# A change to a kernel

A Trainium2 kernel in Tile. Each change is traced through the code before it is run; then its result is given, and at the end why.

## The inputs

From the reference program:

~~~python
D_MODEL = 2048
BATCH = 1
SEQ = 256
DEPTH = 1
GRID_W = 64
WIN_H = 8
WIN_W = 16
Q_BLOCK = 128
HEAD_DIM = 128
NA_WIDTH = D_MODEL // 2
NA_HEADS = NA_WIDTH // HEAD_DIM
SSM_WIDTH = D_MODEL // 4
SSM_CH = 16
SSM_GROUPS = SSM_WIDTH // SSM_CH
SSM_STATE = 64
MEM_WIDTH = D_MODEL // 4
MEM_HEADS = 4
MEM_HEAD_DIM = MEM_WIDTH // MEM_HEADS
N_MEM = 256
MIX_WIDTH = NA_WIDTH + SSM_WIDTH + MEM_WIDTH
IN_WIDTH = 3 * NA_WIDTH + SSM_WIDTH + MEM_WIDTH
D_FF = 4 * D_MODEL
EPS = 1e-6
DT_MIN = 1e-3
DT_MAX = 1e-1
LAM_RE_MAX = -1e-4
kernel_name = "hybrid_natten_s5_memory_block"
_first_inputs = setup_inputs
_narrow_inputs = setup_inputs
~~~

The reference program's inputs, by name, type and shape:

~~~text
x: float32 [1, 256, 2048]
mem: float32 [1, 256, 2048]
norm_mix_pre: float32 [1, 2048]
w_in: float32 [1, 2048, 4096]
na_rpb: float32 [1, 8, 15, 31]
ssm_lam_re: float32 [1, 2, 32, 64]
ssm_lam_im: float32 [1, 2, 32, 64]
ssm_log_dt: float32 [1, 2, 32]
ssm_b_re: float32 [1, 2, 32, 64, 16]
ssm_b_im: float32 [1, 2, 32, 64, 16]
ssm_c_re: float32 [1, 2, 32, 16, 64]
ssm_c_im: float32 [1, 2, 32, 16, 64]
ssm_d: float32 [1, 32, 16]
w_glu: float32 [1, 512, 512]
b_glu: float32 [1, 512]
mem_norm: float32 [1, 2048]
w_mem_kv: float32 [1, 2048, 1024]
out_norm_na: float32 [1, 1024]
out_norm_ssm: float32 [1, 512]
out_norm_mem: float32 [1, 512]
w_out: float32 [1, 2048, 2048]
norm_mix_post: float32 [1, 2048]
norm_mlp_pre: float32 [1, 2048]
w_ff1: float32 [1, 2048, 8192]
w_ff2: float32 [1, 8192, 2048]
norm_mlp_post: float32 [1, 2048]
~~~

## The kernel

This version passes the check below. Parts that the changes do not touch are left out, as marked.

~~~python
import math
from contextlib import ExitStack
import numpy as np
import concourse.bass as bass
import concourse.tile as tile
from concourse import mybir
from concourse._compat import with_exitstack
from concourse.masks import make_identity
F32 = mybir.dt.float32
F32R = mybir.dt.float32r
I32 = mybir.dt.int32
AF = mybir.ActivationFunctionType
# ... lines 13 to 16 left out
D = 2048
KT = D // 128
# ... lines 19 to 23 left out
MEMH = 4
EPS = 1e-6
LAM_RE_MAX = -1e-4
SCALE = 128 ** -0.5
MASKED = -3.0e38
# ... lines 29 to 35 stand in the diff
    def k_outer(m, cols, rows=KT):
        for k in range(rows):
            p.extend((m, k, c) for c in cols)
    def out_outer(m, cols, ks):
# ... lines 40 to 46 stand in the diff
            out_outer("w_in", (h, 8 + h), range(KT))
    out_outer("w_out", range(16), range(12, 16))
    for o in range(0, 16, 2):
        if o == 2 * GLU_AT:
            out_outer("w_glu", range(4), range(4))
        out_outer("w_out", (o, o + 1), range(8))
    out_outer("w_out", range(16), range(8, 12))
    for h in range(2):
        b = HALF * h
        if h == 0:
            k_outer("w_ff1", range(b, b + G1))
            out_outer("w_ff1", range(b + G1, b + HALF), range(KT))
        else:
            out_outer("w_ff1", range(b, b + HALF), range(KT))
        for o in range(4):
            for k in range(b, b + HALF):
                p.extend(("w_ff2", k, c) for c in range(4 * o, 4 * o + 4))
# ... lines 64 to 73 left out
def hybrid_kernel(ctx: ExitStack, tc: tile.TileContext, A: dict, out: bass.AP, dbg=None):
    nc = tc.nc
    ctx.enter_context(tc.manual_schedule())
    mult, add, sub = ALU.mult, ALU.add, ALU.subtract
    V, G, ACT, PE = nc.vector, nc.gpsimd, nc.scalar, nc.tensor
    const = ctx.enter_context(tc.tile_pool(name="const", bufs=1))
    wpool = ctx.enter_context(tc.tile_pool(name="wpool", bufs=3))
    small = ctx.enter_context(tc.tile_pool(name="small", bufs=4))
    ps = ctx.enter_context(tc.tile_pool(name="ps", bufs=1, space=PSUM))
    def acc():
        return ps.tile([128, 512], F32, name="acc", tag="acc", bufs=4)
    def att():
        return ps.tile([128, 512], F32, name="att", tag="att", bufs=2)
    def big():
        return ps.tile([128, 1024], F32, name="big", tag="big", bufs=1)
    def tt(eng, o, a, b, op):
        eng.tensor_tensor(o, a, b, op=op)
    def stt(o, a, s, b, op0, op1):
        V.scalar_tensor_tensor(o, a, s, b, op0=op0, op1=op1)
    def ts(o, a, s1, op0, s2=None, op1=None, eng=None):
        if op1 is None:
            (eng or V).tensor_scalar(o, a, s1, None, op0=op0)
        else:
            (eng or V).tensor_scalar(o, a, s1, s2, op0=op0, op1=op1)
    def act(o, i, f=AF.Copy, **kw):
        ACT.activation(o, i, f, **kw)
    def split(h, l, src, g):
        act(h, src, AF.Copy, scale=g)
        stt(l, src, g, h.bitcast(F32), mult, sub)
    vecs = const.tile([128, NV], F32, name="vecs")
    ACT.dma_start(vecs, A["vecs"])
    lam = const.tile([128, 3, 32], F32, name="lam")
    ACT.dma_start(lam, A["lam"])
    ident = const.tile([128, 128], F32, name="ident")
# ... lines 108 to 142 stand in the diff
        cur, pos = -1, CH
        nd = nv = 0
    def w_dma(upto):
        while W.nd <= min(upto, NCHUNK - 1):
            c = W.nd
            for f in before_dma.pop(c, ()):
                f()
            W.raw[c] = wpool.tile([128, CH * 128], F32, name="wraw", tag="wraw", bufs=3)
            nc.sync.dma_start(W.raw[c], wsrc[c])
            W.nd += 1
    def w_conv(upto):
        while W.nv <= min(upto, NCHUNK - 1):
            c = W.nv
            w_dma(c)
            for f in before_conv.pop(c, ()):
                f()
            h = wpool.tile([128, CH * 128], F32R, name="wh", tag="wh", bufs=3)
            l = wpool.tile([128, CH * 128], F32R, name="wl", tag="wl", bufs=3)
# ... lines 161 to 169 stand in the diff
    def take(n):
        if W.pos == CH:
            if W.cur >= 0:
                del W.con[W.cur]
            W.cur += 1
# ... lines 175 to 181 stand in the diff
        return h[:, a:b], l[:, a:b]
    def mm3(o, wh, wl, xh, xl, start, stop):
        PE.matmul(o, wh, xh, start=start, stop=False, skip_group_check=True)
        PE.matmul(o, wh, xl, start=False, stop=False, skip_group_check=True)
        PE.matmul(o, wl, xh, start=False, stop=stop, skip_group_check=True)
    def mm_tok(o, fh, fl, wh, wl, start, stop):
        PE.matmul(o, fh, wh, start=start, stop=False, skip_group_check=True)
        PE.matmul(o, fh, wl, start=False, stop=False, skip_group_check=True)
        PE.matmul(o, fl, wh, start=False, stop=stop, skip_group_check=True)
    def rms(srcs, inv, name, bank=att, bcast=True):
        p = bank()
        for t in range(2):
            for i, s in enumerate(srcs):
                PE.matmul(p[:, t:t + 1], s[:, t * 128:(t + 1) * 128], ones[:, 0:1], start=(i == 0),
                          stop=(i == len(srcs) - 1), skip_group_check=True)
# ... lines 197 to 211 stand in the diff
            try:
# ... lines 213 to 226 stand in the diff
    a2 = A2.enter_context(tc.tile_pool(name="a2", bufs=1, side="right"))
    xH = a1.tile([128, KT, 256], F32R, name="xH", tag="x16", bufs=2)
    xL = a1.tile([128, KT, 256], F32R, name="xL", tag="x16", bufs=2)
    xst, mst = {}, {}
    sums = {}
    def stage_in(store, src, k0, k1):
        q = k0 // 4
        if q not in store:
            store[q] = a1.tile([128, 4, 256], F32, name="xst", tag="xst", bufs=2)
# ... lines 236 to 242 stand in the diff
        act(q, src, AF.Square, **kw)
        tt(G, sums[name], sums[name], q, add)
    def x_prep(k):
        src = xst[k // 4][:, k % 4, :]
        split(xH[:, k, :], xL[:, k, :], src, col(V_PRE, k))
        sumsq("x", src)
    memS = {}
    def m_prep(k):
        src = mst[k // 4][:, k % 4, :]
        m = a1.tile([128, 2, 256], F32R, name="memS", tag="asb", bufs=4)
        memS[k] = m
        split(m[:, 0, :], m[:, 1, :], src, col(V_MEM, k))
        sumsq("m", src)
    for k0, k1 in ((0, 1), (1, 2), (2, 4), (4, 8), (8, 12), (12, 16)):
        before_dma.setdefault(k0, []).append(lambda k0=k0, k1=k1: stage_in(xst, A["xT"], k0, k1))
    for k0 in range(0, 16, 4):
        before_dma.setdefault(14 + k0, []).append(lambda k0=k0: stage_in(mst, A["memT"], k0, k0 + 4))
    for k in range(KT):
        before_conv.setdefault(k, []).append(lambda k=k: x_prep(k))
        before_conv.setdefault(16 + k, []).append(lambda k=k: m_prep(k))
    n32 = [0]
    def t32(name):
        return const.tile([128, 32], F32, name=name)
    lr, th, r2, lbr, lbi, cfr, cfi = (t32(n) for n in ("lr", "th", "r2", "lbr", "lbi", "cfr", "cfi"))
    pw = const.tile([128, 7, 2, 32], F32, name="pw")
    def s32(name):
        return small.tile([128, 32], F32, name=name, tag=name, bufs=1)
    def exp32(o, x):
        t, n, r, p = s32("et"), s32("en"), s32("er"), s32("ep")
        ni = small.tile([128, 32], I32, name="eni", tag="eni", bufs=1)
        ts(t, x, -87.0, ALU.max, 88.0, ALU.min)
        ts(n, t, 1.4426950408889634, mult, 12582912.0, add)
        ts(n, n, -12582912.0, add)
        stt(r, n, -0.693359375, t, mult, add)
        stt(r, n, 2.12194440054690583e-4, r, mult, add)
        ts(p, r, 1.0 / 5040, mult)
        for c in (1.0 / 720, 1.0 / 120, 1.0 / 24, 1.0 / 6, 0.5, 1.0):
            stt(p, p, c, r, add, mult)
        ts(n, n, 127.0, add, 8388608.0, mult)
        V.tensor_copy(ni, n)
        stt(o, p, 1.0, ni.bitcast(F32), add, mult)
    def lam_task():
# ... lines 285 to 326 stand in the diff
        pc, psn = c, s
        for l in range(7):
            a, b = pw[:, l, 0, :], pw[:, l, 1, :]
            tt(V, t, psn, psn, mult)
# ... lines 331 to 338 stand in the diff
        tt(V, t, li, li, mult)
        tt(V, den, den, t, add)
        V.reciprocal(den, den)
        ts(r, lbr, -1.0, add)
        tt(V, a, r, lr, mult)
        tt(V, b, lbi, li, mult)
        tt(V, a, a, b, add)
        tt(V, cfr, a, den, mult)
        tt(V, a, lbi, lr, mult)
# ... lines 348 to 354 stand in the diff
    def load_b(ut):
        bpad[ut] = a2.tile([128, 2, 2, 4, 32], F32, name="bpad", tag="bpad", bufs=1)
        nc.sync.dma_start(bpad[ut], A["b"][:, ut])
    def load_c(ut):
# ... lines 359 to 364 stand in the diff
        load_b(ut)
        w = W1[ut] = a2.tile([128, 2, 2, 4, 64], F32, name="W1", tag="W1", bufs=1)
        b = bpad[ut]
        for d in range(2):
            ob = w[:, d, :, :, 32:64] if d == 0 else w[:, d, :, :, 0:32]
            ol = w[:, d, :, :, 0:32] if d == 0 else w[:, d, :, :, 32:64]
            t = a2.tile([128, 2, 4, 32], F32, name="pt", tag="pt", bufs=1)
            for (o, s, r_, i_) in ((ob, b[:, d], cfr, cfi), (ol, ob, lbr, lbi)):
                tt(V, t, s, bc4(i_, d, ut)[:, None].to_broadcast([128, 2, 4, 32]), mult)
# ... lines 374 to 380 stand in the diff
            for c in range(2):
                for h in range(2):
# ... lines 383 to 389 stand in the diff
        cc = CC[ut] = a2.tile([128, 2, 2, 2, 4, 32], F32, name="CC", tag="CC", bufs=1)
        for d in range(2):
            C, L = cc[:, d, 0], cc[:, d, 1]
            G.tensor_copy(C[:, 0], c[:, d, 0])
            ts(C[:, 1], c[:, d, 1], -1.0, mult, 0.0, add, eng=G)
            t = a2.tile([128, 2, 4, 32], F32, name="pt2", tag="pt2", bufs=1)
            tt(G, t, C, bc4(lbi, d, ut)[:, None].to_broadcast([128, 2, 4, 32]), mult)
# ... lines 397 to 403 stand in the diff
        p = att()
        w, cc = W1[ut], CC[ut]
        for d in range(2):
            for q in range(4):
                b = (32, 64) if d == 0 else (0, 32)
                for c in range(2):
                    PE.matmul(p[32 * q:32 * q + 32, d * 32:d * 32 + 32], w[:, d, c, q, b[0]:b[1]],
                              cc[:, d, 0, c, q, :], start=(c == 0), stop=(c == 1), skip_group_check=True,
                              tile_position=(0, 32 * q))
        for q in range(4):
            r = slice(32 * q, 32 * q + 32)
            act(BD[r, :, r], p[r, 0:64].rearrange("p (a b) -> p a b", a=2))
        stt(BD, ident[:, None, :].to_broadcast([128, 2, 128]), col(V_D, ut), BD, mult, add)
    def table(ut, d):
        T = TAB[ut, d] = a2.tile([128, 2, 4, 128], F32, name="tab", tag="tab", bufs=2)
        t = a2.tile([128, 2, 4, 64], F32, name="tabt", tag="tabt", bufs=1)
        G.memset(T[:, 0, :, 0:1], 1.0)
        G.memset(T[:, 1, :, 0:1], 0.0)
        for l in range(7):
            k = 1 << l
            def p(c):
                return pw[:, l, c, idx(ut, d)][:, None, :, None].to_broadcast([128, 2, 4, k])
            E, O = T[:, :, :, 0:k], T[:, :, :, k:2 * k]
            tt(G, t[:, :, :, 0:k], E, p(1), mult)
# ... lines 428 to 436 stand in the diff
        X = big()
        X5 = X.rearrange("p (h c s m) -> p h c s m", h=2, c=2, s=2)
        for c in range(2):
            for q in range(4):
                h = 64 * (q % 2)
                PE.matmul(X5[:, q % 2, c, q // 2, :], W1T[ut][h:h + 64, d, c, q // 2, :], U2[h:h + 64, 2 * ut + q // 2, :],
                          start=True, stop=True, skip_group_check=True)
        T = TAB[ut, d]
        AB = a2.tile([128, 2, 2, 512], F32, name="AB", tag="AB", bufs=2)
        a, b = AB[:, 0], AB[:, 1]
        a4 = a.rearrange("p c (q m) -> p c q m", q=4)
        b4 = b.rearrange("p c (q m) -> p c q m", q=4)
        for c in range(2):
            Xc = X5[:, :, c].rearrange("p h s m -> p s h m")
            tt(V, a4[:, c].rearrange("p (s h) m -> p s h m", s=2), Xc,
# ... lines 452 to 461 stand in the diff
                z = a[:, c, q * 128:(q + 1) * 128]
                if d:
# ... lines 464 to 483 stand in the diff
                      stop=False, skip_group_check=True)
        for i in range(2):
            for d in range(2):
                lam_c = (d == 0) == (i == 0)
# ... lines 488 to 491 left out
                                  CC[ut][:, d, 1 if lam_c else 0, c, q, :], HH[ut, d][:, c, q, h0:h0 + n],
                                  start=False, stop=(d == 1 and c == 1), skip_group_check=True,
                                  tile_position=(0, 32 * q))
        y = a2.tile([128, 256], F32, name="gy", tag="gy", bufs=1)
# ... lines 496 to 529 stand in the diff
        yHL["L"] = a2.tile([128, 4, 256], F32R, name="yL", tag="AB", bufs=2)
        half = const.tile([128, 1], F32, name="half")
# ... lines 532 to 540 stand in the diff
                      skip_group_check=True)
        P = a1.tile([128, 2, 256], F32, name="P", tag="asb", bufs=4)
        Pf = P.rearrange("p a b -> p (a b)")
        if bias is None:
            ts(Pf, p, -SCALE, mult)
        else:
            stt(Pf, p, -SCALE, bias.rearrange("p a b -> p (a b)"), mult, sub)
        mn = small.tile([128, 2], F32, name="mn", tag="mn")
        sm = small.tile([128, 2], F32, name="sm", tag="sm")
        V.tensor_reduce(mn, P, axis=AX.X, op=ALU.min)
        for t in range(2):
            act(P[:, t, :], P[:, t, :], AF.Exp, bias=mn[:, t:t + 1], scale=-1.0, accum_out=sm[:, t:t + 1])
# ... lines 553 to 559 stand in the diff
                PE.transpose(p[:, kt * 256 + t * 128:kt * 256 + (t + 1) * 128], P[:, t, kt * 128:(kt + 1) * 128],
# ... lines 561 to 567 stand in the diff
                      skip_group_check=True)
        if gcol is None:
            act(hl, p[:, 0:256])
# ... lines 571 to 582 stand in the diff
    def g0out(o):
# ... lines 584 to 601 stand in the diff
                s = uT[32 * q:32 * q + 32, :, i * 128:(i + 1) * 128]
                if i:
                    act(o, s)
# ... lines 605 to 656 stand in the diff
        biasT[h] = a1.tile([128, 2, 256], F32, name="bias", tag="xst", bufs=2)
        nc.sync.dma_start(biasT[h], A["bias"][h])
    for g in range(2):
        pv2 = [acc(), acc()]
        for k in range(KT):
            wh, wl = take(4)
            for t in range(2):
                s = slice(t * 128, (t + 1) * 128)
                mm_tok(pv2[t], xH[:, k, s], xL[:, k, s], wh, wl, start=(k == 0), stop=(k == KT - 1))
        vt = a1.tile([128, 2, 512], F32, name="v", tag="v", bufs=2)
        for t in range(2):
            act(vt[:, t, :], pv2[t], AF.Copy, scale=rsX[:, t:t + 1])
        for h in range(4 * g, 4 * g + 4):
            load_bias(h)
            pp = acc()
            for j in range(2):
                for k in range(KT):
# ... lines 674 to 698 stand in the diff
        pp = acc()
        for j in range(2):
            for k in range(4):
                wh, wl = take(1)
                mm3(pp[:, j * 256:(j + 1) * 256], wh, wl, mixm[:, 0, k, :], mixm[:, 1, k, :], start=(k == 0),
                    stop=(k == 3))
        tt(V, acc1[:, o:o + 2, :], pp.rearrange("p (a b) -> p a b", a=2),
           st_rx["mo"][:, None, :].to_broadcast([128, 2, 256]), mult)
    drain(nf)
    mixs = {}
    def glu():
# ... lines 710 to 716 left out
        def fin():
            hb = const.tile([128, 4], F32, name="hb")
            ts(hb, vecs[:, V_BGLU:V_BGLU + 4], 0.5, mult)
            g4 = const.tile([128, 4], F32, name="g4")
            ts(g4, vecs[:, V_SSM:V_SSM + 4], 0.25, mult)
            for o in range(4):
                t = a2.tile([128, 256], F32, name="gt", tag="gt", bufs=1)
                act(t, pz[o // 2][:, (o % 2) * 256:(o % 2) * 256 + 256], AF.Tanh, bias=hb[:, o:o + 1], scale=0.5)
# ... lines 725 to 742 stand in the diff
            drain(st)
            gl = glu()
        pp = acc()
        for j in range(2):
            for k in range(8):
                wh, wl = take(1)
                mm3(pp[:, j * 256:(j + 1) * 256], wh, wl, mixn[:, 0, k, :], mixn[:, 1, k, :], start=(k == 0),
                    stop=(k == 7))
        t = a1.tile([128, 2, 256], F32, name="wt", tag="asb", bufs=4)
# ... lines 752 to 757 stand in the diff
        pp = acc()
        for j in range(2):
            for k in range(4):
                wh, wl = take(1)
# ... lines 762 to 767 left out
        else:
            q = a1.tile([128, 2, 256], F32, name="sq2", tag="asb", bufs=4)
            act(q, a, AF.Square)
            if o < 14:
                tt(G, s2, s2, q, add)
            else:
                last.append(q)
        for j in range(2):
            if o < 14:
                act(acc1[:, o + j, :], acc1[:, o + j, :], AF.Copy, scale=col(V_POST, o + j))
# ... lines 778 to 780 left out
    x1 = bp.tile([128, KT, 256], F32, name="x1")
    for k in range(0, KT, 4):
        nc.sync.dma_start(x1[:, k:k + 4, :], A["xT"][:, k:k + 4, :])
    hH = bp.tile([128, KT, 256], F32R, name="hH")
    hL = bp.tile([128, KT, 256], F32R, name="hL")
    q = last[0]
    r1, b1 = run(rms([s2[:, 0, :], s2[:, 1, :], q[:, 0, :], q[:, 1, :]], 1.0 / D, "r1"))
    for j in (14, 15):
        act(acc1[:, j, :], acc1[:, j, :], AF.Copy, scale=col(V_POST, j))
# ... lines 790 to 798 left out
    pg = [acc() for _ in range(4)] + [att(), att()] + [big()]
    def g1out(o):
        return (pg[o // 2] if o < 12 else pg[6])[:, (o % 2) * 256:(o % 2) * 256 + 256]
    for k in range(KT):
        if 0 < k < KT - 2:
            h_prep(k + 2)
        for o in range(G1):
            wh, wl = take(1)
            mm3(g1out(o), wh, wl, hH[:, k, :], hL[:, k, :], start=(k == 0 and o % 2 == 0), stop=(k == KT - 1))
# ... lines 808 to 815 left out
    def load_g3(o):
        g3t[o] = cp.tile([128, 512], F32, name="g3", tag="g3", bufs=2)
        nc.sync.dma_start(g3t[o], A["g3"][:, o * 512:(o + 1) * 512].to_broadcast([128, 512]))
    fs = small.tile([128, 2, 4], F32, name="fs", bufs=1)
    def f_evac(src, o):
# ... lines 821 to 823 left out
        tt(V, f, r, r, mult)
        act(pair2(fH, o), r, AF.Square)
        tt(V, pair2(fL, o), f, pair2(fH, o).bitcast(F32), sub)
    def g1_evac():
# ... lines 828 to 834 stand in the diff
            if k == 0:
                act(s3, x1[:, 0, :], AF.Square)
            else:
                q = cp.tile([128, 256], F32, name="sq3", tag="sq3", bufs=1)
                act(q, x1[:, k, :], AF.Square)
                tt(G, s3, s3, q, add)
            if k % 2 == 1:
                p = att()
                for t in range(2):
                    for j in range(2):
# ... lines 845 to 861 stand in the diff
                    wh, wl = take(1)
                    mm3(pp[:, j * 256:(j + 1) * 256], wh, wl, hH[:, k, :], hL[:, k, :], start=(k == 0),
                        stop=(k == KT - 1))
            f_evac(pp, o)
        if half == 0:
            drain(xt)
        for o in range(4):
# ... lines 869 to 877 left out
            for t in range(2):
                if half == 0:
                    act(facc[:, t, c], po[t])
                else:
# ... lines 882 to 884 left out
                    if o < 3:
                        tt(G, facc[:, t, c], facc[:, t, c], g3t[o][:, :], mult)
# ... lines 887 to 889 left out
    rt = st_rx["r2"]
    r22, r24, v, r = (small.tile([128, 2], F32, name=n, bufs=1) for n in ("r22", "r24", "fv", "fr2"))
    tt(V, r22, rt, rt, mult)
    tt(V, r24, r22, r22, mult)
# ... lines 894 to 900 stand in the diff
        tt(V, facc[:, t, c], facc[:, t, c], g3t[o][:, :], mult)
    for t in range(2):
        for o in range(4):
            c = slice(o * 512, (o + 1) * 512)
            stt(facc[:, t, c], facc[:, t, c], r[:, t:t + 1], x1t[:, t, c], mult, add)
# ... lines 906 to 911 left out
def arrange(inputs):
    I = {k: np.asarray(v) for k, v in inputs.items()}
    f = lambda n: I[n][0]
    def fmajor(a):
        return np.ascontiguousarray(a.T.reshape(KT, 128, a.shape[0]).transpose(1, 0, 2))
    def cols(v):
        return v.reshape(-1, 128).T
    A = {}
    A["w"] = stream({n: f(n) for n in ("w_in", "w_mem_kv", "w_glu", "w_out", "w_ff1", "w_ff2")})
    A["xT"] = fmajor(I["x"][0][PERM])
    A["memT"] = fmajor(I["mem"][0])
    A["vecs"] = np.ascontiguousarray(np.concatenate(
        [cols(f(n)) for n in ("norm_mix_pre", "mem_norm", "out_norm_na", "out_norm_ssm", "out_norm_mem",
                              "norm_mix_post", "norm_mlp_pre", "b_glu")] + [cols(f("ssm_d").reshape(-1))], axis=1))
# ... lines 926 to 953 left out
def kernel(**inputs):
    import concourse.bacc as bacc
    from concourse.bass_utils import run_bass_kernel_spmd
# ... lines 957 to 966 left out
~~~

## The check

Each version is built for the chip and then run in the instruction-level simulator with its race detector on. The run must end, and the outputs must be finite and agree with the reference within bounds. A version can fail by a data race, a semaphore race, a deadlock, NaN or inf, wrong values, a read of memory that it has not written, or a refusal by the build. The simulator fills memory that was never written with NaN and refuses most reads of bytes that still belong to an earlier tile. Tile gives a tile its slot at its first write; tiles of one tag take their slots in the order in which the code first writes them, while other ready work may be reordered; a deadlock over slots is found when the kernel is built.

## Change 1, to the kernel above

~~~diff
--- before.py
+++ after.py
@@ -29,7 +29,7 @@
 CH = 8
 G1 = 14
 HALF = DFF // 2 // 128
-GLU_AT = 5
+GLU_AT = 4
 V_PRE, V_MEM, V_NA, V_SSM, V_MO, V_POST, V_MLP, V_BGLU, V_D, NV = 0, 16, 32, 40, 44, 48, 64, 80, 84, 88
 def plan():
     p = []
@@ -40,7 +40,10 @@
         for c in cols:
             p.extend((m, k, c) for k in ks)
     k_outer("w_in", list(range(24, 28)) + list(range(28, 32)))
-    k_outer("w_mem_kv", range(8))
+    k_outer("w_mem_kv", range(8), KT - 2)
+    for cols in (range(4), range(4, 8)):
+        for k in range(KT - 2, KT):
+            p.extend(("w_mem_kv", k, c) for c in cols)
     for g in range(2):
         k_outer("w_in", range(16 + 4 * g, 20 + 4 * g))
         for h in range(4 * g, 4 * g + 4):
@@ -108,35 +111,49 @@
     make_identity(nc, ident)
     ones = const.tile([128, 2], F32, name="ones")
     G.memset(ones, 1.0)
-    mhalf = const.tile([128, 2], F32, name="mhalf")
-    G.memset(mhalf, -0.5)
     def col(base, i=0):
         return vecs[:, base + i:base + i + 1]
     tasks = []
-    credit = [0.0]
-    TICK = 2650.0
-    def spawn(gen, first=False):
-        tasks.insert(0, gen) if first else tasks.append(gen)
+    room = [0.0, 0.0]
+    TICK, CAP = 2600.0, 5000.0
+    def dv(n, k=1):
+        return k * (100 + 1.04 * n)
+    def pl(n, k=1):
+        return k * (130 + 2.25 * n)
+    def spawn(gen, pri=1):
+        i = sum(1 for t in tasks if t[0] <= pri)
+        tasks.insert(i, (pri, gen))
         return gen
-    def step(g):
+    def live(gen):
+        return any(t[1] is gen for t in tasks)
+    def step(gen):
         try:
-            credit[0] -= next(g) or 0.0
+            c = next(gen) or ()
+            d, p, e = (tuple(c) + (0, 0, 0))[:3]
+            room[0] += e - d
+            room[1] += e - p
         except StopIteration:
-            tasks.remove(g)
-    def tick(conv):
-        credit[0] = min(credit[0] + TICK - conv, 4000.0)
-        for g in list(tasks):
-            if credit[0] <= 0:
+            tasks[:] = [t for t in tasks if t[1] is not gen]
+    def tick(d, p):
+        room[0] = min(room[0] + TICK - d, CAP)
+        room[1] = min(room[1] + TICK - p, CAP)
+        for _, g in list(tasks):
+            if room[0] <= 0 or room[1] <= 0:
                 break
             step(g)
     def drain(g):
-        while g in tasks:
-            step(g)
+        while live(g):
+            for _, t in list(tasks):
+                step(t)
+    def wait_for(g):
+        while live(g):
+            yield ()
     wsrc = A["w"]
     NCHUNK = wsrc.shape[0]
     AHEAD, PREF = 2, 3
     before_dma, before_conv = {}, {}
-    on_pool = set(range(24, 104, 4))
+    pool_share = [False]
+    on_pool = {}
     class W:
         raw = {}
         con = {}
@@ -161,9 +178,10 @@
             r = W.raw.pop(c)
             n = CH * 128
             cuts = [0, 256, n] if c == 0 else [0, n]
+            on_pool[c] = pool_share[0] and room[1] > 2300.0 and room[0] < 3000.0
             for a, b in zip(cuts, cuts[1:]):
                 act(h[:, a:b], r[:, a:b])
-                tt(G if c in on_pool else V, l[:, a:b], r[:, a:b], h[:, a:b].bitcast(F32), sub)
+                tt(G if on_pool[c] else V, l[:, a:b], r[:, a:b], h[:, a:b].bitcast(F32), sub)
             W.con[c] = (h, l)
             W.nv += 1
             w_dma(c + PREF)
@@ -175,7 +193,7 @@
             W.pos = 0
             w_conv(W.cur + AHEAD)
             if W.cur > 0:
-                tick(0.0 if W.cur + AHEAD in on_pool else 1262.0)
+                tick(0.0 if on_pool.get(W.cur + AHEAD) else 1200.0, 2400.0 if on_pool.get(W.cur + AHEAD) else 0.0)
         h, l = W.con[W.cur]
         a, b = W.pos * 128, (W.pos + n) * 128
         W.pos += n
@@ -197,15 +215,17 @@
         v = small.tile([128, 2], F32, name="rv", tag="rv")
         ts(v, p[:, 0:2], inv, mult, EPS, add)
         r = const.tile([128, 2], F32, name="rs_" + name)
-        newton(r, v)
-        yield 1000
+        rsqrt(r, v)
+        yield 2200, 0, 400
         if not bcast:
             return r, None
-        b = const.tile([128, 256], F32, name="rb_" + name, tag="rb", bufs=4)
+        yield ()
+        b = const.tile([128, 256], F32, name="rb_" + name, tag="rb", bufs=3)
         for t in range(2):
             PE.matmul(p[:, 256 + t * 128:256 + (t + 1) * 128], r[:, t:t + 1].to_broadcast([128, 128]), ident,
                       start=True, stop=True, skip_group_check=True)
         act(b, p[:, 256:512])
+        yield 0, 0, 400
         return r, b
     def run(g):
         while True:
@@ -213,14 +233,17 @@
                 next(g)
             except StopIteration as e:
                 return e.value
-    def newton(r, v):
+    def rsqrt(r, v):
+        h = small.tile([128, 2], I32, name="rh", tag="rh")
         y = small.tile([128, 2], F32, name="ry", tag="ry")
         t = small.tile([128, 2], F32, name="rt", tag="rt")
-        tt(G, y, v, mhalf, ALU.pow)
-        tt(V, t, y, y, mult)
-        tt(V, t, t, v, mult)
-        ts(t, t, -0.5, mult, 1.5, add)
-        tt(V, r, y, t, mult)
+        ts(h, v.bitcast(I32), 1, ALU.logical_shift_right)
+        ts(y.bitcast(I32), h, -1.0, mult, 1597463007.0, add)
+        for i in range(4):
+            tt(V, t, y, y, mult)
+            tt(V, t, t, v, mult)
+            ts(t, t, -0.5, mult, 1.5, add)
+            tt(V, r if i == 3 else y, y, t, mult)
     A1 = ExitStack()
     A2 = ExitStack()
     a1 = A1.enter_context(tc.tile_pool(name="a1", bufs=1, side="left"))
@@ -236,7 +259,7 @@
         nc.sync.dma_start(store[q][:, k0 - 4 * q:k1 - 4 * q, :], src[:, k0:k1, :])
     def sumsq(name, src, eng=None, **kw):
         if name not in sums:
-            sums[name] = a1.tile([128, 256], F32, name="sum_" + name, tag="sums", bufs=3)
+            sums[name] = a1.tile([128, 256], F32, name="sum_" + name, tag="sums", bufs=2)
             act(sums[name], src, AF.Square, **kw)
             return
         q = a1.tile([128, 256], F32, name="sq", tag="sq", bufs=2)
@@ -285,42 +308,47 @@
         LR, LI, LD = lam[:, 0, :], lam[:, 1, :], lam[:, 2, :]
         dt, mag = s32("dt"), s32("mag")
         exp32(dt, LD)
-        yield 3500
+        yield 2500,
         ts(lr, LR, LAM_RE_MAX, ALU.min)
         tt(V, mag, lr, dt, mult)
         exp32(mag, mag)
-        yield 3500
+        yield 2800,
         tt(V, th, LI, dt, mult)
         k, r, y, sn, cs = s32("k"), s32("r"), s32("y"), s32("sn"), s32("cs")
-        ts(k, th, 1.0 / (2 * math.pi), mult, 12582912.0, add)
+        ts(k, th, 2 / math.pi, mult, 12582912.0, add)
         ts(k, k, -12582912.0, add)
-        stt(r, k, -6.28125, th, mult, add)
-        stt(r, k, -1.93500518798828125e-3, r, mult, add)
-        stt(r, k, -(2 * math.pi - 6.28125 - 1.93500518798828125e-3), r, mult, add)
-        ts(r, r, 0.5, mult)
+        stt(r, k, -1.5703125, th, mult, add)
+        stt(r, k, -4.837512969970703125e-4, r, mult, add)
+        stt(r, k, -(math.pi / 2 - 1.5703125 - 4.837512969970703125e-4), r, mult, add)
         tt(V, y, r, r, mult)
-        sc = [(-1.0) ** i / math.factorial(2 * i + 1) for i in range(7)]
-        cc = [(-1.0) ** i / math.factorial(2 * i) for i in range(8)]
-        ts(sn, y, sc[6], mult)
+        sc = [(-1.0) ** i / math.factorial(2 * i + 1) for i in range(6)]
+        cc = [(-1.0) ** i / math.factorial(2 * i) for i in range(7)]
+        ts(sn, y, sc[5], mult)
+        for i in range(4, 0, -1):
+            stt(sn, sn, sc[i], y, add, mult)
+        tt(V, sn, sn, r, mult)
+        tt(V, sn, sn, r, add)
+        ts(cs, y, cc[6], mult)
         for i in range(5, 0, -1):
-            stt(sn, sn, sc[i], y, add, mult)
-        stt(sn, sn, 1.0, r, add, mult)
-        ts(cs, y, cc[7], mult)
-        for i in range(6, 0, -1):
             stt(cs, cs, cc[i], y, add, mult)
         ts(cs, cs, 1.0, add)
-        yield 5000
-        tt(V, cs, cs, sn, mult)
-        ts(cs, cs, 2.0, mult)
-        tt(V, sn, sn, sn, mult)
-        ts(sn, sn, -2.0, mult, 1.0, add)
-        c, s, t = sn, cs, y
-        tt(V, k, c, c, mult)
-        tt(V, t, s, s, mult)
-        tt(V, k, k, t, add)
-        ts(k, k, -0.5, mult, 1.5, add)
-        tt(V, c, c, k, mult)
-        tt(V, s, s, k, mult)
+        yield 3500,
+        q, c, s, t = s32("q"), s32("c"), s32("s"), s32("t")
+        ts(q, k, 0.25, mult, 12582912.0, add)
+        ts(q, q, -12582912.0, add)
+        stt(k, q, -4.0, k, mult, add)
+        tt(V, q, k, k, mult)
+        ts(y, q, 1.0, ALU.is_equal)
+        tt(V, k, k, y, mult)
+        ts(y, q, 0.0, ALU.is_equal)
+        ts(q, q, 4.0, ALU.is_equal)
+        tt(V, y, y, q, sub)
+        tt(V, c, cs, y, mult)
+        tt(V, t, sn, k, mult)
+        tt(V, c, c, t, sub)
+        tt(V, s, sn, y, mult)
+        tt(V, t, cs, k, mult)
+        tt(V, s, s, t, add)
         tt(V, lbr, mag, c, mult)
         tt(V, lbi, mag, s, mult)
         tt(V, r2, mag, mag, mult)
@@ -331,8 +359,17 @@
             tt(V, a, pc, pc, mult)
             tt(V, a, a, t, sub)
             stt(b, pc, 2.0, psn, mult, mult)
+            if l == 0:
+                tt(V, k, a, a, mult)
+                tt(V, t, b, b, mult)
+                tt(V, k, k, t, add)
+                ts(k, k, -0.5, mult, 1.5, add)
+                tt(V, a, a, k, mult)
+                tt(V, b, b, k, mult)
             pc, psn = a, b
-        yield 9000
+            if l in (0, 3):
+                yield 3000,
+        yield 1600,
         den, a, b = k, s32("ca"), s32("cb")
         li = LI
         tt(V, den, lr, lr, mult)
@@ -348,7 +385,7 @@
         tt(V, b, r, li, mult)
         tt(V, a, a, b, sub)
         tt(V, cfi, a, den, mult)
-        yield 3000
+        yield 2200,
     def idx(ut, d):
         return slice(ut * 8 + d * 4, ut * 8 + d * 4 + 4)
     bpad, cpad = {}, {}
@@ -359,6 +396,7 @@
         cpad[ut] = a2.tile([128, 2, 2, 4, 32], F32, name="cpad", tag="cpad", bufs=1)
         nc.sync.dma_start(cpad[ut], A["c"][:, ut])
     W1, W1T, CC, TAB, HH = {}, {}, {}, {}, {}
+    TABOK, units = set(), []
     def bc4(x, d, ut):
         return x[:, idx(ut, d)][:, :, None].to_broadcast([128, 4, 32])
     def prep_b(ut):
@@ -374,7 +412,8 @@
                 tt(V, o, s, bc4(r_, d, ut)[:, None].to_broadcast([128, 2, 4, 32]), mult)
                 tt(V, o[:, 0], o[:, 0], t[:, 1], sub)
                 tt(V, o[:, 1], o[:, 1], t[:, 0], add)
-                yield 1500
+                yield 2 * dv(256) + 2 * dv(128),
+        yield ()
         wt = W1T[ut] = a2.tile([128, 2, 2, 2, 128], F32, name="W1T", tag="W1T", bufs=2)
         for d in range(2):
             p = att()
@@ -383,7 +422,7 @@
                     PE.transpose(p[:, (2 * c + h) * 128:(2 * c + h + 1) * 128],
                                  w[:, d, c, 2 * h:2 * h + 2, :].rearrange("p a b -> p (a b)"), ident)
             act(wt[:, d].rearrange("p a b c -> p (a b c)"), p)
-        yield 0
+            yield 0, 0, 440
     def prep_c(ut):
         load_c(ut)
         c = cpad[ut]
@@ -397,7 +436,7 @@
             tt(G, L, C, bc4(lbr, d, ut)[:, None].to_broadcast([128, 2, 4, 32]), mult)
             tt(G, L[:, 0], L[:, 0], t[:, 1], add)
             tt(G, L[:, 1], L[:, 1], t[:, 0], sub)
-            yield 0
+            yield 0, 1000 + 2 * pl(256) + 2 * pl(128)
     BD = const.tile([128, 2, 128], F32, name="BD")
     G.memset(BD, 0.0)
     def k0(ut):
@@ -428,9 +467,10 @@
             tt(G, O, E, p(0), mult)
             tt(G, O[:, 0], O[:, 0], t[:, 1, :, 0:k], sub)
             tt(G, O[:, 1], O[:, 1], t[:, 0, :, 0:k], add)
-            if l in (4, 5):
-                yield 0
-        yield 0
+            if l in (3, 4, 5):
+                yield 0, {3: 2800, 4: 1200, 5: 2200}[l]
+        yield 0, 4100
+        TABOK.add((ut, d))
     uT = a2.tile([128, 4, 256], F32, name="uT")
     U2 = a2.tile([128, 8, 128], F32, name="U2")
     def unit(ut, d):
@@ -452,10 +492,10 @@
                T[:, 0].rearrange("p (s h) m -> p s h m", s=2), mult)
             tt(V, b4[:, c].rearrange("p (s h) m -> p s h m", s=2), Xc,
                T[:, 1].rearrange("p (s h) m -> p s h m", s=2), mult)
-        yield 2500
+        yield dv(512, 4), 0, 1750
         tt(V, a[:, 0], a[:, 0], b[:, 1], add if d == 0 else sub)
         tt(V, a[:, 1], a[:, 1], b[:, 0], sub if d == 0 else add)
-        yield 1450
+        yield dv(512, 2),
         for q in range(4):
             i = ut * 8 + d * 4 + q
             for c in range(2):
@@ -464,20 +504,19 @@
                     z = z[:, ::-1]
                 V.tensor_tensor_scan(z, r2[:, i:i + 1].to_broadcast([128, 128]), z, 0.0, op0=mult, op1=add)
             if q == 1:
-                yield 1300
-        yield 1300
+                yield dv(130, 4),
+        yield dv(130, 4),
         Hd = HH[ut, d] = a2.tile([128, 2, 4, 128], F32, name="H", tag="H", bufs=2)
         tt(V, Hd, a4, T[:, 0][:, None].to_broadcast([128, 2, 4, 128]), mult)
         tt(G, b4, a4, T[:, 1][:, None].to_broadcast([128, 2, 4, 128]), mult)
-        yield 1262
+        units.append(1)
+        yield dv(1024), pl(1024)
         tt(G, Hd[:, 0], Hd[:, 0], b4[:, 1], sub if d == 0 else add)
         tt(G, Hd[:, 1], Hd[:, 1], b4[:, 0], add if d == 0 else sub)
-        yield 0
+        yield 0, pl(512, 2)
     yg = a2.tile([128, 4, 256], F32, name="yg")
     yHL = {}
     def ssm_out(ut):
-        k0(ut)
-        yield 800
         p = att()
         for i in range(2):
             PE.matmul(p[:, i * 128:(i + 1) * 128], BD[:, i, :], uT[:, ut, i * 128:(i + 1) * 128], start=(i == 0),
@@ -496,34 +535,39 @@
         t = a2.tile([128, 256], F32, name="gt", tag="gt", bufs=1)
         act(y, p[:, 0:256])
         act(t, p[:, 0:256], AF.Square)
-        yield 0
+        yield 0, 0, 2500
         ts(t, t, 0.044715, mult, 1.0, add, eng=G)
         tt(G, t, t, y, mult)
         act(t, t, AF.Tanh, scale=math.sqrt(2.0 / math.pi))
-        yield 0
+        yield 0, pl(256, 2)
         stt(yg[:, ut, :], t, 1.0, y, add, mult)
         if dbg:
             dbg(f"y{ut}", y)
-        yield 550
+        yield dv(256),
     ssm_done = []
+    def tab_task():
+        for n in range(8):
+            while n - len(units) >= 2:
+                yield ()
+            yield from table(n // 2, n % 2)
     def ssm_task():
         yield from prep_b(0)
-        yield from table(0, 0)
         while not ssm_done:
-            yield 0
+            yield ()
         for ut in range(4):
             yield from prep_c(ut)
             for d in range(2):
-                n = ut * 2 + d + 1
-                tb = table(n // 2, n % 2) if n < 8 else iter(())
-                for c in unit(ut, d):
-                    next(tb, None)
-                    yield c
-                for _ in tb:
-                    yield 0
+                while (ut, d) not in TABOK:
+                    yield ()
+                yield from unit(ut, d)
+                if d == 0:
+                    k0(ut)
+                    yield 500, 0, 600
+            nx = prep_b(ut + 1) if ut < 3 else iter(((), ()))
+            for c in (next(nx), next(nx)):
+                yield c
             yield from ssm_out(ut)
-            if ut + 1 < 4:
-                yield from prep_b(ut + 1)
+            yield from nx
         yield from ssm_fin()
     def ssm_fin():
         yHL["H"] = a2.tile([128, 4, 256], F32R, name="yH", tag="AB", bufs=2)
@@ -532,9 +576,10 @@
         V.memset(half, 0.5)
         for ut in range(4):
             split(yHL["H"][:, ut, :], yHL["L"][:, ut, :], yg[:, ut, :], half)
-            yield 550
+            yield dv(256),
     def att_task(qk, vt, bias, hl, name, gcol):
         q, k = qk[:, 0, :], qk[:, 1, :]
+        yield ()
         p = att()
         for t in range(2):
             PE.matmul(p[:, t * 256:(t + 1) * 256], q[:, t * 128:(t + 1) * 128], k, start=True, stop=True,
@@ -553,7 +598,8 @@
         V.reciprocal(sm, sm)
         for t in range(2):
             ts(P[:, t, :], P[:, t, :], sm[:, t:t + 1], mult)
-        yield 2400
+        yield 2 * dv(512) + 700, 0, 860
+        yield ()
         p = att()
         for kt in range(2):
             for t in range(2):
@@ -561,7 +607,7 @@
                              ident)
         PT = a1.tile([128, 2, 256], F32, name="PT", tag="asb", bufs=4)
         act(PT.rearrange("p a b -> p (a b)"), p)
-        yield 0
+        yield 0, 0, 440
         p = att()
         for kt in range(2):
             PE.matmul(p[:, 0:256], vt[:, kt, :], PT[:, kt, :], start=(kt == 0), stop=(kt == 1),
@@ -571,12 +617,15 @@
         else:
             split(hl[0], hl[1], p[:, 0:256], gcol)
         sumsq(name, p[:, 0:256])
-        yield 550 if gcol is not None else 0
-    lt = spawn(lam_task())
-    st = spawn(ssm_task())
+        yield dv(256) if gcol is not None else 0, pl(256), 860
+    def first():
+        yield from lam_task()
+        spawn(tab_task(), 8)
+        yield from ssm_task()
+    st = spawn(first(), 9)
     st_rx = {}
     def rx_task():
-        yield 0
+        yield ()
         st_rx["t"], st_rx["b"] = yield from rms([sums["x"]], 1.0 / D, "x", acc)
     pu = big()
     pq = [att(), att()]
@@ -584,18 +633,19 @@
         return pu[:, o * 256:(o + 1) * 256] if o < 4 else pq[(o - 4) // 2][:, (o % 2) * 256:(o % 2) * 256 + 256]
     for k in range(KT):
         if k == 14:
-            rx = spawn(rx_task(), first=True)
+            rx = spawn(rx_task(), pri=1)
         for o in range(8):
             wh, wl = take(1)
             mm3(g0out(o), wh, wl, xH[:, k, :], xL[:, k, :], start=(k == 0 and o % 2 == 0), stop=(k == KT - 1))
-    qkm = [a1.tile([128, 2, 256], F32, name=f"qkm{h}", tag="qk", bufs=4) for h in range(MEMH)]
+    qkm = a1.tile([128, MEMH, 2, 256], F32, name="qkm")
     drain(rx)
     def g0_evac():
         b = st_rx["b"]
         tt(V, uT, pu.rearrange("p (a b) -> p a b", a=4), b[:, None, :].to_broadcast([128, 4, 256]), mult)
-        for h in range(MEMH):
-            tt(V, qkm[h][:, 0, :], pq[h // 2][:, (h % 2) * 256:(h % 2) * 256 + 256], b, mult)
-        yield 3300
+        for j in range(2):
+            tt(V, qkm[:, 2 * j:2 * j + 2, 0, :], pq[j].rearrange("p (a b) -> p a b", a=2),
+               b[:, None, :].to_broadcast([128, 2, 256]), mult)
+        yield dv(1024) + dv(512, 2),
         for q in range(4):
             for i in range(2):
                 o = U2[64 * (q % 2) + 32 * i:64 * (q % 2) + 32 * i + 32, q // 2:8:2, :]
@@ -605,52 +655,58 @@
                 else:
                     V.tensor_copy(o, s)
             if q == 1:
-                yield 800
+                yield dv(300, 2),
         ssm_done.append(1)
         if dbg:
             dbg("uT", uT.rearrange("p a b -> p (a b)"))
-        yield 800
-    ge = spawn(g0_evac(), first=True)
+        yield dv(300, 2),
+    ge = spawn(g0_evac(), pri=1)
     def rm_task():
-        yield 0
+        yield ()
         st_rx["mt"], st_rx["mb"] = yield from rms([sums["m"]], 1.0 / D, "m")
     pk = [acc(), acc()]
     pv = [acc(), acc()]
-    for k in range(KT):
-        if k == 14:
-            rm = spawn(rm_task(), first=True)
+    def mem_k(k):
         for o in range(4):
             wh, wl = take(1)
             m = memS[k]
             mm3(pk[o // 2][:, (o % 2) * 256:(o % 2) * 256 + 256], wh, wl, m[:, 0, :], m[:, 1, :],
                 start=(k == 0 and o % 2 == 0), stop=(k == KT - 1))
+    def mem_v(k):
         wh, wl = take(4)
+        m = memS[k]
         for t in range(2):
             s = slice(t * 128, (t + 1) * 128)
             mm_tok(pv[t], m[:, 0, s], m[:, 1, s], wh, wl, start=(k == 0), stop=(k == KT - 1))
+    for k in range(KT):
+        if k == 14:
+            rm = spawn(rm_task(), pri=1)
+        if k < KT - 2:
+            mem_k(k)
+            mem_v(k)
+    for f in (mem_k, mem_v):
+        for k in range(KT - 2, KT):
+            f(k)
     drain(ge)
     drain(rm)
+    pool_share[0] = True
     mixm = a1.tile([128, 2, MEMH, 256], F32R, name="mixm")
     yna = a1.tile([128, NAH, 256], F32, name="yna")
     rsX, rbX = st_rx["t"], st_rx["b"]
     memt = []
+    vm = a1.tile([128, 2, 512], F32, name="v", tag="v", bufs=2)
+    for j in range(2):
+        tt(V, qkm[:, 2 * j:2 * j + 2, 1, :], pk[j].rearrange("p (a b) -> p a b", a=2),
+           st_rx["mb"][:, None, :].to_broadcast([128, 2, 256]), mult)
+    for t in range(2):
+        act(vm[:, t, :], pv[t], AF.Copy, scale=st_rx["mt"][:, t:t + 1])
     def mem_task():
-        rt, rb = st_rx["mt"], st_rx["mb"]
-        vm = a1.tile([128, 2, 512], F32, name="v", tag="v", bufs=2)
-        for t in range(2):
-            act(vm[:, t, :], pv[t], AF.Copy, scale=rt[:, t:t + 1])
-        yield 1000
-        for j in range(2):
-            for h in (2 * j, 2 * j + 1):
-                tt(V, qkm[h][:, 1, :], pk[j][:, (h % 2) * 256:(h % 2) * 256 + 256], rb, mult)
-        yield 1900
         for h in range(MEMH):
-            yield from att_task(qkm[h], vm[:, :, h * 128:(h + 1) * 128], None, (mixm[:, 0, h, :], mixm[:, 1, h, :]),
+            yield from att_task(qkm[:, h], vm[:, :, h * 128:(h + 1) * 128], None, (mixm[:, 0, h, :], mixm[:, 1, h, :]),
                                 "mo", col(V_MO, h))
         r, b = yield from rms([sums["mo"]], 1.0 / 512, "mo")
         st_rx["mo"] = b
-        yield 800
-    mt = spawn(mem_task(), first=True)
+    mt = spawn(mem_task(), pri=1)
     naT = []
     biasT = {}
     def load_bias(h):
@@ -674,25 +730,22 @@
                     wh, wl = take(1)
                     mm3(pp[:, j * 256:(j + 1) * 256], wh, wl, xH[:, k, :], xL[:, k, :], start=(k == 0),
                         stop=(k == KT - 1))
-            qk = a1.tile([128, 2, 256], F32, name="qk", tag="qk", bufs=4)
+            qk = a1.tile([128, 2, 256], F32, name="qk", tag="qk", bufs=2)
             tt(V, qk, pp.rearrange("p (a b) -> p a b", a=2), rbX[:, None, :].to_broadcast([128, 2, 256]), mult)
             hh = h % 4
             naT.append(spawn(att_task(qk, vt[:, :, hh * 128:(hh + 1) * 128], biasT[h], yna[:, h, :], "na", None),
-                             first=True))
+                             pri=1))
     drain(mt)
     acc1 = a1.tile([128, 16, 256], F32, name="acc1", tag="x16", bufs=2)
     mixn = a1.tile([128, 2, NAH, 256], F32R, name="mixn", tag="x16", bufs=2)
     def na_fin():
-        for t in naT:
-            while t in tasks:
-                yield 0
         for h in range(NAH):
+            yield from wait_for(naT[h])
             split(mixn[:, 0, h, :], mixn[:, 1, h, :], yna[:, h, :], col(V_NA, h))
-            yield 550
+            yield dv(256),
         r, b = yield from rms([sums["na"]], 1.0 / 1024, "na")
         st_rx["na"] = b
-        yield 800
-    nf = spawn(na_fin(), first=True)
+    nf = spawn(na_fin(), pri=1)
     def pair2(ap, o):
         return ap[:, o:o + 2, :].rearrange("p a b -> p (a b)")
     for o in range(0, 16, 2):
@@ -725,18 +778,18 @@
                 stt(yg[:, o, :], t, 1.0, yg[:, o, :], add, mult)
                 sumsq("s", yg[:, o, :], scale=0.25)
                 if o % 2:
-                    yield 1100
+                    yield dv(256, 2), pl(256, 2)
+            yield ()
             r, b = yield from rms([sums["s"]], 1.0 / 512, "s")
-            yield 800
             mixs["H"] = a2.tile([128, 4, 256], F32R, name="mixsH", tag="AB", bufs=2)
             mixs["L"] = a2.tile([128, 4, 256], F32R, name="mixsL", tag="AB", bufs=2)
             for o in range(4):
                 tt(V, yg[:, o, :], yg[:, o, :], b, mult)
                 split(mixs["H"][:, o, :], mixs["L"][:, o, :], yg[:, o, :], g4[:, o:o + 1])
-                yield 1100
+                yield dv(256, 2),
             if dbg:
                 dbg("ys", yg.rearrange("p a b -> p (a b)"))
-        return spawn(fin(), first=True)
+        return spawn(fin(), pri=1)
     gl = None
     for o in range(0, 16, 2):
         if o == 2 * GLU_AT:
@@ -752,6 +805,7 @@
         tt(V, t, pp.rearrange("p (a b) -> p a b", a=2), st_rx["na"][:, None, :].to_broadcast([128, 2, 256]), mult)
         tt(G, acc1[:, o:o + 2, :], acc1[:, o:o + 2, :], t, add)
     drain(gl)
+    pool_share[0] = False
     last = []
     s2 = a1.tile([128, 2, 256], F32, name="s2")
     for o in range(0, 16, 2):
@@ -828,7 +882,7 @@
         for o in range(0, G1, 2):
             src = pg[o // 2][:, 0:512]
             f_evac(src, o)
-            yield 1500
+            yield dv(512, 2),
     s3 = cp.tile([128, 256], F32, name="s3")
     def x1_task():
         for k in range(KT):
@@ -845,17 +899,16 @@
                         PE.transpose(p[:, t * 256 + j * 128:t * 256 + (j + 1) * 128],
                                      x1[:, k - 1 + j, t * 128:(t + 1) * 128], ident)
                 act(x1t[:, :, (k - 1) * 128:(k + 1) * 128], p.rearrange("p (t n) -> p t n", t=2))
-                yield 300
+                yield 0, pl(256, 2), 440
         rt, _ = yield from rms([s3], 1.0 / D, "r2", bcast=False)
         st_rx["r2"] = rt
-        yield 800
-    ge = spawn(g1_evac())
+    ge = spawn(g1_evac(), 2)
     for half in range(2):
         o0 = G1 if half == 0 else 0
         for o in range(o0, HALF, 2):
             if half == 0 and o == o0 + 4:
                 drain(ge)
-                xt = spawn(x1_task())
+                xt = spawn(x1_task(), 3)
             pp = acc()
             for j in range(2):
                 for k in range(KT):
@@ -894,7 +947,7 @@
     V.tensor_reduce(v, fs, axis=AX.X, op=add)
     tt(V, v, v, r24, mult)
     ts(v, v, 1.0 / D, mult, EPS, add)
-    newton(r, v)
+    rsqrt(r, v)
     tt(V, r, r, r22, mult)
     o, c = 3, slice(3 * 512, 4 * 512)
     for t in range(2):
~~~

### Trace

1. Hunks in order.
- `GLU_AT` 5 to 4. `w_mem_kv` rows 14 and 15 are streamed columns 0-3 first, then 4-7.
- `mhalf` goes. The scheduler becomes `room[0]`/`room[1]` with priorities, and `drain` steps every task. `on_pool` is decided per chunk.
- `rms` gets more yields and `rb` goes from 4 to 3 slots. `newton` becomes an integer-seeded `rsqrt`. `sums` goes from 3 to 2.
- `lam_task` gets quadrant reduction and tiles q, c, s, t. Tables move to `tab_task`. `k0` moves ahead of `ssm_out`, and `prep_b(ut+1)` is split around it.
- `qkm` becomes one tile, tag `qk` goes from 4 to 2, and the memory evacuation is inlined. The rest is mostly yield costs.

2. Stream order. Rows 0-13 are one chunk each (16-29). Chunk 30 is `mem_k(14)`, `mem_k(15)`: 8 blocks. Chunk 31 is two `take(4)`. The kernel's `for f in (mem_k, mem_v)` matches the plan. Is `memS[15]` ready at chunk 30? It hangs on conversion 31, which runs when cur=29 calls `w_conv(31)`. Its `asb` slot (4 slots) follows `memS[11]`, last read in chunk 27. Starts at k=0 and stops at k=15 still hold. `GLU_AT` is read by both plan and loop, so they agree.

3. Yield types. `tuple(c)` would fail on a non-zero plain number. Every printed yield is a tuple, `()` or has a trailing comma; `yield dv(256) if gcol is not None else 0, pl(256), 860` parses as three items. No plain numeric yield remains in the printed lines.

4. `rsqrt`. The shift acts on raw bits of a positive fp32. `ts(y.bitcast(I32), h, -1.0, mult, 1597463007.0, add)` is fp32 arithmetic; the Trainium skill (DVE perf modes) says integers are exact only below 2^24, so the seed is off by some tens of integer units, far below its own 3% error. Four Newton steps reach fp32. `r` is written only at i=3. The immediate 1 with a bit operation is a raw pattern by the scalar-operands page; a Python integer fits that.

5. Sine and cosine. k = round(th·2/π); 1.5703125 + 0.00048375 + remainder is π/2. The sine loop gives y(sc1+…), then times r plus r; the cosine adds 1. After `stt(k, q, -4.0, k, mult, add)`, k lies in {-2..2}. For k=1: q=1, k=1, y=0, so c=-sn and s=cs, right. For k=±2: q=4, k=0, y=-1, right. For k=0: y=1. `t` is now its own tile and the loop's `tt(V, t, psn, psn, mult)` uses it. Normalising `pw[:,0]` by 1.5-0.5(a²+b²) is right. All new tiles are written before they are read.

6. Does `prep_b(0)` take an `att` bank while `pq = [att(), att()]` still accumulates? That would stop PE for good. Each tick adds 1400 to `room[0]`. Lambda costs 2500, 2800, 3500, 3000, 3000, 1600, 2200. Steps fall on ticks 1, 2, 4, 7, 9, 11, 12, leaving -1800; tick 13 gives -400. Tick 14 (cur=14, `rx` just spawned) gives 1000: `rx` yields `()`, then the lambda generator ends, `tab_task` is spawned and the first W1 step runs (1198). Tick 15 runs the x `rms` on `acc`, leaving about -598.

7. Now `drain(rx)` steps all three tasks. Round 1: `rx` to its `yield ()`, table step, second W1 step. Round 2: broadcast, third W1 step. Round 3: `rx` ends, fourth W1 step. The transposes need two more steps, since `yield ()` stands before `wt`. `room[0]` is then about -3790, so three ticks pass before anything steps, and `ge` at priority 1 steps first. Its first step evacuates `pu` and both `pq`. The bank is freed ahead of any transpose in program order, so this closes with one pass to spare.

8. Other `att` holders. Apart from `pq` and `pg`, only `rms` keeps a bank across yields; `att_task`, `prep_b`, `k0` and `ssm_out` read theirs out before yielding. Printed `rms` calls never overlap: m is drained before `mem_task`, mo before `nf`, na before s. One bank is held and one circulates; slots come from a free pool, so the circulating one is enough. Where `pz` lives is left out.

9. Slots cut down. `rb`: x, m, mo; na follows m, read by the inlined `qkm`; s follows x, whose last reader is the final `qk` scaling; r1 follows mo, read in the first `w_out` loop. `sums`: mo follows x, na follows m, s follows mo. Each predecessor's last read is already issued.

10. `qk` with 2 slots. A head takes 4 chunks, and `qk(h)` is read at its task's second step. `qk(h+2)` comes 8 ticks after the spawn of h. Largest single debt is the table's 4100 of pool, cleared in about two ticks at 2600, and att tasks have priority 1. Two steps in 8 ticks hold. `bias` (2 slots on the sync queue) needs the same step by about 4 ticks plus the prefetched chunks, which also holds.

11. `v` with vm, vt0, vt1: vt1 is written 8+16+8 = 32 ticks after `mem_task` is spawned. The last vm read is about step 20. Average demand of the V and pool tasks is below the income, since tables wait for units, so about one step per tick is had. vt0 may also be free by then. `asb` sees at most about mt plus two heads, one tile each, of 4 slots. This rests on an estimate.

12. Tables and SSM. `n - len(units) >= 2` lets table 2 start only after `units.append(1)`, which follows both T reads of unit 0; `tab` has 2 slots. `TABOK` gates each unit. `W1` has 1 slot: `prep_b(ut+1)` starts after `k0(ut)`, its last reader. `CC[ut]` is read by `ssm_out(ut)` before `prep_c(ut+1)`. `BD` likewise. `drain(st)` steps `tab_task` too, so neither starves.

13. Space. `qkm` 8 KiB, `qk` down 4, `sums` down 1, `rb` down 1, four small tiles 0.5: about +2.5 KiB. The printed tiles sum to roughly 199 KiB against 208. It fits by a margin above 5 KiB.

14. Weighing. No fault was followed to a failure. The riskiest new access is the `W1T` transposes' `att` bank against the open `pq` banks, closed by `yield ()` before `wt` and by `spawn(g0_evac(), pri=1)`. What remains open is the estimated pacing in 10 and 11, where a miss would be a deadlock. The forecast is a pass.

Verdict before the run: it passes the check (chance of passing: 74 in 100).

### Result

The version passed the check.

## Why change 1 passed

A near version deadlocked:

~~~text
DeadlockException: Deadlock detected!
Tile wh_1629 (needed by I-1631, InstActivation from kernel.py::102) is waiting for a slot of tag 'wh' (without tag= or offset=, a tile's tag is its name) of pool 'wpool' (bufs=3); all of that tag's slots are held by wh_1455, wh_1489, wh_1611.
Tile acc_1609 (needed by I-1617, InstMatmult from kernel.py::206) is waiting for a slot of tag 'acc' (without tag= or offset=, a tile's tag is its name) of pool 'ps' (bufs=4); all of that tag's slots are held by acc_930, acc_931, acc_932, acc_933.
[cut]
~~~

From that version to this one:

~~~diff
--- before.py
+++ after.py
@@ -695,13 +695,11 @@
     rsX, rbX = st_rx["t"], st_rx["b"]
     memt = []
+    vm = a1.tile([128, 2, 512], F32, name="v", tag="v", bufs=2)
+    for j in range(2):
+        tt(V, qkm[:, 2 * j:2 * j + 2, 1, :], pk[j].rearrange("p (a b) -> p a b", a=2),
+           st_rx["mb"][:, None, :].to_broadcast([128, 2, 256]), mult)
+    for t in range(2):
+        act(vm[:, t, :], pv[t], AF.Copy, scale=st_rx["mt"][:, t:t + 1])
     def mem_task():
-        rt, rb = st_rx["mt"], st_rx["mb"]
-        vm = a1.tile([128, 2, 512], F32, name="v", tag="v", bufs=2)
-        for t in range(2):
-            act(vm[:, t, :], pv[t], AF.Copy, scale=rt[:, t:t + 1])
-        for j in range(2):
-            tt(V, qkm[:, 2 * j:2 * j + 2, 1, :], pk[j].rearrange("p (a b) -> p a b", a=2),
-               rb[:, None, :].to_broadcast([128, 2, 256]), mult)
-        yield dv(512, 2),
         for h in range(MEMH):
             yield from att_task(qkm[:, h], vm[:, :, h * 128:(h + 1) * 128], None, (mixm[:, 0, h, :], mixm[:, 1, h, :]),
~~~

The tightest place is the handover of the four `acc` banks. `pk` and `pv` take all four (`bufs=4`), and the next loop opens with `pv2 = [acc(), acc()]`. In the passing version the two `tt(V, qkm[...` and two `act(vm[:, t, :], pv[t], ...)` stand before `mem_task` is even spawned, so all four banks are read out ahead of the first `pv2` matmul.

In the near version these reads were the first step of `mem_task`. `spawn` only inserts a task; `tick` steps it only while both `room` values are positive. `take` also calls `w_conv` before `tick`. The message fits: `acc_1609` (likely `pv2`) waits while `acc_930` to `acc_933` (likely `pk`, `pv`) are held. PE then releases no converted weights, so the Activation for `wh_1629` waits. The evacuations, likely issued behind it, never run.

The rule comes from the code and the message: under `manual_schedule`, a slot's last reader must not be issued, on its own engine, behind work that waits for that slot directly or through another engine. The older kernel also evacuated inside `mem_task`; its `drain` charged only the drained task, so credit was likely positive at the next tick (not computed here; that kernel passes the check).

On a chip. No chip run of this version is shown, and a pass in the simulator leaves that open.

The trace in hindsight. The forecast was right, but the deciding `acc` handover was never traced. Step 1 notes that "the memory evacuation is inlined", and step 8 covers only `att`; steps 6 and 7 applied the same kind of check to `pq`.

Step 7 is false in "three ticks pass before anything steps". From about -3790, ticks of 1400 give -2390, -990, then 410: two pass idle and the third steps `ge`. The closure stands.

Step 13's "roughly 199 KiB" shows no addition and is too low: the slots of the printed tiles in `const`, `wpool`, `small`, `a1` and `a2` add to about 205 KiB even without `s2`, so the "margin above 5 KiB" is false too; the build settles only that it fits. Steps 10 and 11 rest on estimated pacing; the pass settles that no deadlock follows there. Step 8 leaves `pz` open.

To carry over. When a budgeted task list issues the reads that free PSUM slots, and a phase holds every slot of a tag, check that those reads are issued, on their own engines, ahead of work that waits for those slots directly or through another engine, since spawning a task issues nothing.
